# A change to a kernel

A Trainium2 kernel in raw Bass. Each change is traced through the code before it is run; then its result is given, and at the end why.

## The inputs

From the reference program:

~~~python
D_MODEL = 1024
BATCH = 1
SEQ = 256
DEPTH = 2
GRID_W = 64
CTX_LEN = 256
HEAD_DIM = 64
N_SLOTS = D_MODEL // HEAD_DIM
CONV_CH = D_MODEL // 2
CONV_W = 3
NA_HEADS = N_SLOTS // 2
NA_ROWS = 8
NA_COLS = 16
SWA_HEADS = N_SLOTS // 2
SWA_KV_HEADS = max(1, SWA_HEADS // 4)
SWA_WINDOW = 128
BLOCK = 128
DIFF_HEADS = N_SLOTS // 4
D_FF = 256 * math.ceil(8 * D_MODEL / 3 / 256)
N_EXPERTS = 8
TOP_K = 2
D_FF_EXPERT = D_FF // 2
ROPE_THETA = 10000.0
EPS = 1e-6
NEG = -1e30
N_EVEN = (DEPTH + 1) // 2
N_ODD = DEPTH // 2
NA_W = NA_HEADS * HEAD_DIM
EV_Q = 3 * CONV_CH + NA_W
EV_KV = 2 * NA_W
EV_OUT = CONV_CH + NA_W
C_Q = SWA_HEADS * HEAD_DIM
C_KV = SWA_KV_HEADS * HEAD_DIM
D_QK = DIFF_HEADS * 2 * HEAD_DIM
D_V = DIFF_HEADS * 2 * HEAD_DIM
OD_Q = C_Q + D_QK
OD_KV = 2 * C_KV + D_QK + D_V
OD_OUT = C_Q + D_V
NORM_EPS = 1e-6
D_FF_2 = 2816
CONV_CH_2 = 1024
CONV_WIDTH = 31
SSM_D_INNER = 1024
SSM_HEAD_DIM = 64
SSM_HEADS = SSM_D_INNER // SSM_HEAD_DIM
SSM_GROUPS = 2
def setup_inputs(seed=0):
    out = dict(first_inputs(seed))
    for name, value in second_inputs(seed + 1).items():
        if name != "x":
            out[name + "_2"] = value
    return out
def setup_inputs(seed=0):
    import zlib
    import numpy as np
    out = dict(_drawn_inputs(seed))
    spreads = {}
    factors = {'ev_q_g': 8.0,
     'ev_k_g': 8.0,
     'ev_rpb': 8.0,
     'od_cq_g': 8.0,
     'od_ck_g': 8.0,
     'od_sink': 8.0,
     'od_dq_g': 6.592,
     'od_dk_g': 3.808,
     'od_lam_q1': 2.892,
     'od_lam_k2': 4.086,
     'od_subln_g': 3.364,
     'conv_dw_b_2': 2.708,
     'conv_ln_b_2': 5.211,
     'ssm_conv_b_2': 3.173}
    for name, (base, spread) in spreads.items():
        noise = np.random.default_rng([zlib.crc32(name.encode()), seed]).standard_normal(out[name].shape)
        drawn = base * np.exp(spread * noise) if base else spread * noise
        out[name] = jnp.asarray(drawn.astype(out[name].dtype))
    for name, factor in factors.items():
        out[name] = (out[name] * factor).astype(out[name].dtype)
    return out
~~~

## The kernel

This version passes the check below. Parts that the changes do not touch are left out, as marked.

~~~python
from contextlib import ExitStack
import concourse.bass as bass
from concourse import mybir
import numpy as np
F32 = mybir.dt.float32
F32R = mybir.dt.float32r
ACT = mybir.ActivationFunctionType
ALU = mybir.AluOpType
AX = mybir.AxisListType
P = 128
TOK = 256
NT = TOK // P
D = 1024
KD = D // P
N = 512
# ... lines 16 to 51 left out
        self.eng, self.sem, self.plan, self.key, self.n = eng, sem, plan, key, 0
# ... lines 53 to 62 left out
def constants():
# ... lines 64 to 66 left out
    after = (i[:, None] > i[None, :]) * 1.0
# ... lines 68 to 73 left out
    before = np.broadcast_to((e[None, :] < e[:, None]).reshape(1, -1) * 1.0, (P, EXPERTS * EXPERTS))
# ... lines 75 to 89 left out
    dist = -np.maximum(rel, 0)
    dil = [np.where((rel >= 0) & (rel % d == 0) & (rel // d <= 128), 0.0, -1e30) for d in (1, 4, 16)]
    flat = lambda a: np.ascontiguousarray(np.asarray(a, np.float32).reshape(P, -1))
    return {
        "k_base": flat(base), "k_near": flat(near), "k_band": flat(band),
        "k_rope": flat(np.concatenate([ropec, ropes], 1)), "k_dist": flat(dist),
        "k_dil": flat(np.stack(dil, 1)),
    }
def program(nc, a, out, plan):
# ... lines 99 to 102 left out
    def sem(name):
        if name not in sems:
            sems[name] = ctx.enter_context(nc.semaphore(name))
        return sems[name]
# ... lines 107 to 114 left out
    xhi = sb("xhi", [P, KD, TOK], F32R)
# ... lines 116 to 122 left out
    ident, upto, after = kb[:, 0:P], kb[:, P:2 * P], kb[:, 2 * P:3 * P]
    pick_lat, pick_ctx = kb[:, 3 * P:4 * P], kb[:, 4 * P:5 * P]
    before = kb[:, 5 * P:5 * P + 64]
# ... lines 126 to 150 left out
    def region(prefix, **parts):
        inner = ExitStack()
        got = {}
        for name, (shape, dt) in parts.items():
            got[name] = inner.enter_context(nc.sbuf_tensor(f"{prefix}_{name}", shape, dt, align_bytes=128))
# ... lines 156 to 165 left out
    R_O = region("o", pl=([P, NT, OW], F32), pc=([P, NT, OW - OQ], F32), sq=([P, NT, QK], F32),
                 gain=([P, 4, HD], F32), qT=([P, 8, TOK], F32), kT=([P, 6, 2 * TOK], F32),
                 band=([P, NT, TOK], F32R), rope=([P, 2, NT, HD], F32), one=([P, P], F32R),
# ... lines 169 to 182 left out
    R_A = region("a", p=([P, NT, QKV], F32), qT=([P, 12, TOK], F32), kT=([P, 12, TOK], F32),
                 dist=([P, NT, TOK], F32R), dil=([P, 3, NT, TOK], F32R), slope=([P, 8, P], F32R),
                 one=([P, P], F32R))
    psum = [ctx.enter_context(nc.psum_tensor(f"bank{i}", [P, N], F32)) for i in range(8)]
    G, U, O, T = psum[0:2], psum[2:4], psum[4:6], psum[6:8]
# ... lines 188 to 222 left out
        def after(self, name):
            if not plan["dry"]:
                key, n = old[name]
                self.eng.wait_ge(sem(f"{key}_done"), n)
# ... lines 227 to 229 left out
    class Split:
# ... lines 231 to 281 left out
        def first(self):
            self.until = None
            for _ in range(2):
# ... lines 285 to 287 left out
    class Use:
# ... lines 289 to 292 left out
        def tile_by_tile(self, xh, xl, k0, kt, n, banks, start, stop, mark=False):
            cut = 1 if kt == 2 else 2
            for t, bank in enumerate(banks):
# ... lines 296 to 299 left out
                for j, (b0, b1) in enumerate(((0, cut), (cut, kt))):
# ... lines 301 to 303 left out
                    for k in range(b0, b1):
                        xk_h, xk_l = xh[:, k0 + k, tok], xl[:, k0 + k, tok]
                        w_h, w_l = whi[s][:, k - b0, 0:n], wlo[s][:, k - b0, 0:n]
                        nc.tensor.matmul(bank[:, 0:n], xk_h, w_h, start=start and k == 0, stop=False)
                        nc.tensor.matmul(bank[:, 0:n], xk_h, w_l, start=False, stop=False)
                        ins = nc.tensor.matmul(bank[:, 0:n], xk_l, w_h, start=False, stop=stop and k == kt - 1)
# ... lines 310 to 315 left out
        def unit(self, xh, xl, k0, kt, n, banks, start, stop):
# ... lines 317 to 319 left out
            for j, (b0, b1) in enumerate(((0, cut), (cut, kt))):
# ... lines 321 to 325 left out
                for t, bank in enumerate(banks):
                    for k in range(b0, b1):
# ... lines 328 to 332 left out
                        nc.tensor.matmul(bank[:, 0:n], xk_h, whi[s][:, wk, 0:n], start=first, stop=False)
                        ins = nc.tensor.matmul(bank[:, 0:n], xk_h, wlo[s][:, wk, 0:n], start=False,
                                               stop=last and xl is None)
                        if xl is not None:
                            ins = nc.tensor.matmul(bank[:, 0:n], xk_l, whi[s][:, wk, 0:n], start=False,
# ... lines 338 to 396 left out
    class FfnPe(Ffn):
# ... lines 398 to 405 left out
        def pair(self, n, former, also=None, later=None):
            self.eng.wait_ge(sem("silu_done"), self.pairs.at(0))
            self.s.unit(xhi, xlo, 0, 4, n, G, True, False)
# ... lines 409 to 412 left out
            self.s.unit(xhi, xlo, 4, 4, n, G, False, True)
            self.eng.wait_ge(sem("product_ready"), self.pairs.at(0))
            self.eng.wait_ge(sem("y_done"), self.ys.at(0))
            self.s.unit(xhi, xlo, 0, 4, n, U, True, False)
            if later:
                later()
            self.s.unit(xhi, xlo, 4, 4, n, U, False, True)
# ... lines 420 to 440 left out
    class FfnAct(Ffn):
# ... lines 442 to 454 left out
        def pair(self, n, former, tile, roots=None):
            def silu():
# ... lines 457 to 459 left out
                for t in range(NT):
                    ins = nc.scalar.activation(sg[:, t, 0:n], G[t][:, 0:n], ACT.Silu,
# ... lines 462 to 468 left out
        def down(self, f, post=None):
            ws = widths(f)
            last = len(spans(f // P)) - 1
            for c, banks in enumerate((O, U)):
                for n, _ in enumerate(spans(f // P)):
# ... lines 474 to 479 left out
    class FfnDve(Ffn):
# ... lines 481 to 509 left out
        def down(self, f, post=None):
            ws = widths(f)
            last = len(spans(f // P)) - 1
            for c, banks in enumerate((O, U)):
# ... lines 514 to 520 left out
                for n, _ in enumerate(spans(f // P)):
# ... lines 522 to 560 left out
        def after(self, *names):
            for name in names:
                if plan["dry"]:
                    continue
                key, n = old[name]
                self.eng.wait_ge(sem(f"{key}_done"), n)
    def blocks(cols_, order):
        return [b if isinstance(b, tuple) else (b, min(N, cols_ - b)) for b in (order or range(0, cols_, N))]
    def narrow_units(s, k, cols_, order):
        units = [n for _, n in blocks(cols_, order) for _ in range(k // P // 4)]
# ... lines 571 to 576 left out
    def project_pe(e, s, xs, cols_, tag, extra=None, order=None, by_tile=False):
        for i, (c, n) in enumerate(blocks(cols_, order)):
            if e.outs.n >= 3:
                e.eng.wait_ge(sem("out_done"), e.outs.n - 2)
            total = sum(k for _, _, k in xs)
            done = 0
            for xh, xl, k in xs:
                for k0 in range(0, k, 4):
                    banks = (G, U, O)[e.outs.n % 3]
# ... lines 586 to 593 left out
    def project_act(e, s, k, cols_, to, extra=None, post=None, order=None, scale=None, roots=None):
        narrow_units(s, k, cols_, order)
        for i, (c, n) in enumerate(blocks(cols_, order)):
            banks = (G, U, O)[e.outs.n % 3]
            def take():
                if post:
                    post(c // N, banks)
                    e.eng.sem_inc(sem("out_done"), 1)
# ... lines 602 to 607 left out
                ins.then_inc(sem("out_done"), 1)
            for u in range(k // P // 4):
                if post and c + N >= cols_ and u == k // P // 4 - 1:
                    s.last(lambda done: post(1, banks, done))
                    e.eng.sem_inc(sem("out_done"), 1)
# ... lines 613 to 617 left out
    def project_dve(e, s, k, cols_, extra=None, post=None, order=None):
        narrow_units(s, k, cols_, order)
        for i, (c, n) in enumerate(blocks(cols_, order)):
            banks = (G, U, O)[e.outs.n % 3]
# ... lines 622 to 648 left out
    def norm_banks(e, projection):
# ... lines 650 to 653 left out
        pairs = [G, U, O]
        pairs.pop(e.outs.n % 3)
        return pairs[0] + pairs[1]
    def norm_act(e, src, tag, scale, shift, *deps):
# ... lines 658 to 662 left out
        for k in range(KD):
            if k % 2 == 0:
                e.after(f"{tag}:xT{k // 2}")
            bank = banks[k // 2][:, (k % 2) * TOK:(k % 2) * TOK + TOK]
            bias = shift(k) if shift else 0.0
            e.put(nc.scalar.activation(xf[:, k, :], bank, ACT.Identity, bias=bias, scale=scale(k)),
# ... lines 669 to 676 left out
    def norm_dve(e, src, tag, to=None):
        hi, lo = to or (xhi, xlo)
# ... lines 679 to 700 left out
    def turn_banks(e, tag, posted):
# ... lines 702 to 704 left out
        return (G, U, O)[pair], T
# ... lines 706 to 723 left out
    def raw_act(e, s, tag, of, gain_, posted):
        banks = turn_banks(e, tag, posted)
        def high(t, half):
            e.after(f"{tag}:xT{t}{half}")
            for k in range(4):
                e.put(nc.scalar.activation(xhi[:, 4 * half + k, t * P:t * P + P], banks[t][half][:, k * P:k * P + P],
# ... lines 730 to 744 left out
    def raw_dve(e, s, tag, of, gain_, posted):
        banks = turn_banks(e, tag, posted)
        def low(t, half):
            e.after(f"{tag}:hi{t}{half}")
            for k in range(4):
                kk, tok = 4 * half + k, slice(t * P, t * P + P)
                e.put(nc.vector.scalar_tensor_tensor(out=xlo[:, kk, tok], in0=banks[t][half][:, k * P:k * P + P],
                                                     scalar=gain_(kk), in1=xhi[:, kk, tok].bitcast(F32),
# ... lines 753 to 811 left out
    def vector_columns_dve(e, st):
        e.after(f"vec cols_ps{st}")
        at = 0
        for p in ((0, 3), (1, 4))[st]:
            for row, _ in vec_sums(p):
# ... lines 817 to 862 left out
    def resid_half_dve(e, hh, tag, outs, c):
        e.after(tag + ":gate")
        e.eng.wait_ge(sem("out_done"), outs + c + 1)
# ... lines 866 to 873 left out
    def resid_dve(e, hh, tag, outs=None, banks=GATES):
        e.after(tag + ":gate")
        if outs is not None:
            e.eng.wait_ge(sem("out_done"), outs)
# ... lines 878 to 931 left out
    def late(l, st, chunk_, turn_=None):
# ... lines 933 to 948 left out
    def mod_chunk_pe(e, s):
        if e.outs.n >= 3:
            e.eng.wait_ge(sem("out_done"), e.outs.n - 2)
        bank = (G, U, O)[e.outs.n % 3][0]
        for k0 in (0, 4):
            s.unit(spad, None, k0, 4, N, [bank], k0 == 0, k0 == 4)
        e.outs.n += 1
    def column_products(bank, rows, chunks):
        for i in [4 * c + k for c in chunks for k in range(4)]:
            ins = nc.tensor.matmul(bank[:, 2 * i:2 * i + 2], rows[0:5, i * P:i * P + P], pick[0:5, :],
# ... lines 959 to 963 left out
    def mod_pe(e, s):
        e.after("spad")
        for n, c in enumerate(EARLY):
# ... lines 967 to 969 left out
            if n == 1:
                e.eng.wait_ge(sem("out_done"), 2)
# ... lines 972 to 976 left out
    def last_early_pe(e):
        e.eng.wait_ge(sem("out_done"), 4)
        e.put(column_products(EARLY_COLS[1], mr, EARLY[2:4]), "mod0:cols1")
        e.after("in_e0:x1")
    def late_pe(e, s, l, st):
        def turn_():
            e.eng.wait_ge(sem("out_done"), e.outs.n - 1)
# ... lines 984 to 986 left out
    def mod_chunk_act(e, s, c):
        bank = (G, U, O)[e.outs.n % 3][0]
# ... lines 989 to 992 left out
        def take():
            nc.scalar.activation(to, bank[0:4, :], ACT.Copy).then_inc(sem("out_done"), 1)
# ... lines 995 to 1005 left out
    def first_norm_act(e, half):
        banks = norm_banks(e, "first")
        scale, shift = modulated(0, 0, 0)
        e.after(f"mod0:{half}")
        for k in range(4 * half, 4 * half + 4):
            e.after(f"in_e0:xT{k // 2}")
            bank = banks[k // 2][:, (k % 2) * TOK:(k % 2) * TOK + TOK]
            e.put(nc.scalar.activation(xf[:, k, :], bank, ACT.Identity, bias=shift(k), scale=scale(k)), f"in_e0:xf{k}")
    def mod_chunk_dve(e, s):
        s.step()
        s.step()
        e.outs.n += 1
    def mod_columns_dve(e, i, gain, cols_, name, bank=None):
        e.after(cols_)
        e.link(nc.vector.tensor_copy(mod[:, 2 * i:2 * i + 2, :, :].rearrange("p a k s -> p (a k s)"),
                                     (bank or psum[7])[:, 0:32]))
        for st in range(2):
            e.link(nc.vector.scalar_tensor_tensor(out=scal[:, i, :, st], in0=mod[:, 2 * i + 1, :, st],
                                                  scalar=1.0, in1=gain, op0=ALU.add, op1=ALU.mult), name)
    def mod_dve(e, s):
        for n, c in enumerate(EARLY):
            mod_chunk_dve(e, s)
            if n == 0:
                params_dve(e)
            elif n == 1:
                norm_scaled_dve(e, h, "in_e0")
                early_columns_dve(e, 0)
            elif n == 2:
                cut_x(e, "in_e0", range(2), lambda b: f"in_e0:xf{2 * b + 1}")
        early_columns_dve(e, 1)
        cut_x(e, "in_e0", range(2, 4), lambda b: f"in_e0:xf{2 * b + 1}")
    def early_columns_dve(e, half):
        e.after(f"mod0:cols{half}")
        ks = slice(4 * half, 4 * half + 4)
        got = EARLY_COLS[half][:, 0:32].rearrange("p (a k s) -> p a k s", a=2, s=2)
        for i in range(2):
            e.link(nc.vector.tensor_copy(mod[:, i, ks, :], got[:, i, ks, :]))
        for st in range(2):
            e.link(nc.vector.scalar_tensor_tensor(out=scal[:, 0, ks, st], in0=mod[:, 1, ks, st], scalar=1.0,
                                                  in1=gain1(0)[:, ks], op0=ALU.add, op1=ALU.mult), f"mod0:{half}")
    def cut_pair(e, name, b, of=None):
        of = xf if of is None else of
        flat = lambda ap: ap[:, 2 * b:2 * b + 2, :].rearrange("p k t -> p (k t)")
        e.link(nc.vector.tensor_copy(flat(xhi), flat(of)))
        e.put(nc.vector.tensor_tensor(flat(xlo), flat(of), flat(xhi).bitcast(F32), ALU.subtract),
              (f"{name}:x{b}", f"{name}:x"))
    class Early:
        def __init__(self, tag, of, rows, turned, banks, scale, shift):
            self.tag, self.of, self.rows, self.turned = tag, of, rows, turned
            self.banks, self.scale, self.shift = banks, scale, shift
        def squares_act(self, e, t):
            e.put(nc.scalar.activation(self.rows(t), self.of[:, t, :], ACT.Square, scale=D ** -0.5,
                                       accum_out=row_root(t)), f"{self.tag}:ss{t}")
        def scaled_dve(self, e, t):
            e.after(f"{self.tag}:root{t}")
            e.put(nc.vector.tensor_scalar(self.rows(t), self.of[:, t, :], row_root(t), None, ALU.mult),
                  f"{self.tag}:xn{t}")
        def turn_pe(self, e, r):
            e.after(f"{self.tag}:xe0" if r else f"{self.tag}:xn1")
            e.put(turn_pairs(self.banks, self.rows, r * N), f"{self.tag}:xT{r}")
        def out_act(self, e, r):
            e.after(f"{self.tag}:xT{r}")
            for k in range(4):
                kk = 4 * r + k
                e.put(nc.scalar.activation(self.turned[:, kk, :], self.banks[k // 2][:, k % 2 * TOK:k % 2 * TOK + TOK],
                                           ACT.Identity, bias=self.shift(kk), scale=self.scale(kk)),
                      f"{self.tag}:xe{r}")
        def cut_dve(self, e, s, r):
            e.after(f"{self.tag}:xe{r}")
            e.eng.wait_ge(sem("w_used"), twice(s.used, 0))
            for b in (2 * r, 2 * r + 1):
                cut_pair(e, self.tag, b, self.turned)
    def modulated(i, st, layer):
        scal_, mod_ = (scal1, mod1) if layer else (scal, mod)
        return lambda k: scal_[:, i, k, st:st + 1], lambda k: mod_[:, 2 * i, k, st:st + 1]
    def cut_x(e, name, pairs, dep):
        for b in pairs:
            e.after(dep(b))
            cut_pair(e, name, b)
    prob = [tmp[:, i, 0:N] for i in range(2)]
# ... lines 1086 to 1091 stand in the diff
        def scores(i):
            it = items[i]
            if ready:
                ready(e, i)
            if i >= 2:
                e.eng.wait_ge(sem("exp_done"), base + i - 1)
            bank = SC[i % 2]
            n = it["n"]
            adds = it["adds"]
            nc_last = nc.tensor.matmul(bank[:, 0:n], it["q"], it["k"], start=True, stop=not adds)
            for j, (l_, r_) in enumerate(adds):
                nc_last = nc.tensor.matmul(bank[:, 0:r_.shape[-1]], l_, r_, start=False, stop=j == len(adds) - 1)
            nc_last.then_inc(sem("scores"), 1)
        def outputs(i):
            it = items[i]
            e.eng.wait_ge(sem("probT_done"), base + i + 1)
            if it.get("o_free"):
                it["o_free"](e)
            kt = it["n"] // P
            for k in range(kt):
                ins = nc.tensor.matmul(it["o"], probT[i % 2][:, k * P:k * P + P], it["v"][k],
                                       start=k == 0, stop=k == kt - 1)
            ins.then_inc(sem("out_ready"), 1)
        scores(0)
        for i in range(last):
            if i + 1 < last:
                scores(i + 1)
            e.eng.wait_ge(sem("exp_done"), base + i + 1)
            if i >= 2:
                e.eng.wait_ge(sem("probT_done"), base + i - 1)
            if turn:
                turn(e, i)
            for k in range(items[i]["n"] // P):
                ins = nc.tensor.transpose(PT[i % 2][:, k * P:k * P + P], prob[i % 2][:, k * P:k * P + P], ident)
            ins.then_inc(sem("prob_turned"), 1)
            if i >= 1:
                outputs(i - 1)
            if aside:
                aside(e, i)
        outputs(last - 1)
    def attn_dve(e, base, items, floor, *deps, every=None):
        e.after(*deps)
        def take(i):
            e.eng.wait_ge(sem("prob_turned"), base + i + 1)
            if i >= 2:
                e.eng.wait_ge(sem("out_ready"), base + i - 1)
            n = items[i]["n"]
            nc.vector.tensor_copy(probT[i % 2][:, 0:n], PT[i % 2][:, 0:n]).then_inc(sem("probT_done"), 1)
        for i, it in enumerate(items):
            e.eng.wait_ge(sem("scores"), base + i + 1)
            col = negm[:, i:i + 1]
            if floor and floor(i) is not None:
                e.link(nc.vector.tensor_reduce(col, SC[i % 2][:, 0:it["n"]], AX.X, ALU.max, negate=True))
                nc.vector.tensor_tensor(col, col, floor(i), ALU.min).then_inc(sem("max_done"), 1)
            else:
                nc.vector.tensor_reduce(col, SC[i % 2][:, 0:it["n"]], AX.X, ALU.max, negate=True)\
                    .then_inc(sem("max_done"), 1)
            if i >= 1:
                take(i - 1)
            if every:
                every(i)
        take(len(items) - 1)
    def attn_act(e, base, items, also=None):
        for i, it in enumerate(items):
            if also:
                also(i)
            e.eng.wait_ge(sem("max_done"), base + i + 1)
            if i >= 2:
                e.eng.wait_ge(sem("prob_turned"), base + i - 1)
            nc.scalar.activation(prob[i % 2][:, 0:it["n"]], SC[i % 2][:, 0:it["n"]], ACT.Exp,
                                 bias=negm[:, i:i + 1], accum_out=den[:, i:i + 1]).then_inc(sem("exp_done"), 1)
    def paired(ap, half):
        return ap.rearrange("p (j s d) -> p j s d", s=2, d=HD)[:, :, half, :]
    def over(col_ap, heads, width):
        return col_ap.rearrange("p (h o) -> p h o", o=1).broadcast_to([P, heads, width])
    p_e, qT, kT, cT = R_E["p"], R_E["qT"], R_E["kT"], R_E["cT"]
    NA_H = 8
    def odd_queries(st, block):
        c = 1536 + block % 2 * TOK
        return p_e[:, st, block // 2, c:c + TOK]
# ... lines 1172 to 1223 left out
        both = p_e[:, st, t, 1536:2560].rearrange("p (a h d) -> p a h d", a=2, d=HD)
# ... lines 1225 to 1241 left out
    def even_ctx_dve(e, i, outs):
        if i < NT:
            if i == 0:
                e.eng.wait_ge(sem("out_done"), outs)
# ... lines 1246 to 1261 left out
    def even_lat_act(e, i, outs):
# ... lines 1263 to 1268 left out
        if i in (6, 7):
            if i == 6:
                e.eng.wait_ge(sem("out_done"), outs + 3)
            even_squares_act(e, 0, i - 6)
    def even_ctx_act(e, i, outs):
        if i == 4:
            even_q_out(e, 0, T)
        if i == 6:
            e.eng.wait_ge(sem("out_done"), outs + 3)
# ... lines 1278 to 1286 left out
        if i == 19:
            even_q_out(e, 1, (G, U, O)[(outs + 10) % 3])
# ... lines 1289 to 1294 left out
    def even_ctx_pe(e, i):
# ... lines 1296 to 1308 left out
        if i == 4:
            e.after("convT0", "qk_e:1")
            e.put(turn_pairs(T, rows_(1), 2048), "kT_ps1")
            e.eng.wait_ge(sem("out_done"), e.outs.n - 1)
            e.put(turn_pairs((G, U, O)[(e.outs.n + 1) % 3], rows_(1), 1536), "qT_ps1")
# ... lines 1314 to 1340 left out
    def conv_tile_dve(e, st, b, to=None, gate=None):
# ... lines 1342 to 1383 left out
    pl, pc, sq, gain, qTo, kTo, band, rope, unit_, gcos, gsin = (
        R_O[n] for n in ("pl", "pc", "sq", "gain", "qT", "kT", "band", "rope", "one", "gcos", "gsin"))
# ... lines 1386 to 1392 left out
    def odd_out_pe(e, s, k0):
        for c, banks in enumerate((G, U)):
            s.unit(xhi, xlo, k0, 4, N, banks, k0 == 0, k0 == 4)
# ... lines 1396 to 1398 left out
    def odd_out_act(e, s):
        for c, banks in enumerate((G, U)):
            def take():
                for t in range(NT):
                    ins = nc.scalar.activation(y[:, t, c * N:c * N + N], banks[t][:, :], ACT.Copy)
                ins.then_inc(sem("out_done"), 1)
# ... lines 1405 to 1472 left out
    def odd_keys_pool(e):
        quad = lambda ap: ap.rearrange("p (h a b c) -> p h a b c", a=2, b=2, c=16)
        e.after("sq_k1")
        for t in range(NT):
# ... lines 1477 to 1486 left out
            for hd, n, _ in K_PARTS:
# ... lines 1488 to 1510 left out
    def odd_q_act(e, i, outs):
# ... lines 1512 to 1516 left out
        if i == 4:
            e.eng.wait_ge(sem("out_done"), outs + 2)
            for t in range(NT):
                e.put(nc.scalar.activation(sq[:, t, 0:OQ], pl[:, t, 0:OQ], ACT.Square), f"sq_q{t}")
    def odd_q_dve(e, s, i, outs):
# ... lines 1522 to 1526 left out
        if i == 4:
            e.after("odd tables")
            e.eng.wait_ge(sem("out_done"), outs + 2)
# ... lines 1530 to 1538 left out
    def odd_k_act(e, i, outs):
        if i == 0:
            e.eng.wait_ge(sem("out_done"), outs)
# ... lines 1542 to 1547 left out
        if i == 4:
            e.eng.wait_ge(sem("out_done"), outs + 2)
# ... lines 1550 to 1606 left out
    def key_banks(e):
        pairs = [G, U, O]
        pairs.pop((e.outs.n - 1) % 3)
        return pairs
    def odd_k_pe(e):
        twins, diffs = key_banks(e)
        e.eng.wait_ge(sem("out_done"), e.outs.n - 1)
# ... lines 1614 to 1626 left out
        e.eng.wait_ge(sem("out_done"), e.outs.n)
# ... lines 1628 to 1721 left out
    def diff_scale_dve(e, half, t):
        r = den[:, W_END + 8 * half:W_END + 8 * half + 8].rearrange("p (h i t) -> p h i t", i=2, t=NT)
        for i, to in enumerate((diff_head(half, t), diff_other[half][:, t * 2 * P:t * 2 * P + 2 * P])):
            bank = psum[4 + 2 * half + t][:, :].rearrange("p (h i d) -> p h i d", h=2, i=2)
            e.link(nc.vector.tensor_tensor(two_heads(to), bank[:, :, i, :],
# ... lines 1727 to 1771 left out
    UNITS = [(2, 2, n) for n in widths(FE) for _ in range(PER_PAIR)] + \
        [(min(2, kt), max(0, kt - 2), N) for _ in range(2) for _, kt in EXPERT_SPANS]
# ... lines 1774 to 1782 left out
    def router_pe(e):
        for k in range(KD):
            e.after(f"moe:xf{k}")
            for t in range(NT):
                ins = nc.tensor.matmul(G[t][:, 0:EXPERTS], xf[:, k, t * P:t * P + P],
# ... lines 1788 to 1814 left out
    def router_dve(e):
        e.after("logits")
        for t in range(NT):
            e.link(nc.vector.tensor_copy(logits[:, t, :], G[t][:, 0:EXPERTS]))
# ... lines 1819 to 1868 left out
    def select_pe(e, i):
        banks = G
# ... lines 1871 to 1879 left out
    def gather_pe(e, i, r):
        n = wide(i) * P
        for banks, rows in ((G, xmhi), (T, xmlo)):
# ... lines 1883 to 1889 left out
    def gather_act(e, i, r):
        w = wide(i)
        e.after(f"moe_ps{i}{r}")
        for banks, x_ in ((G, xhi), (T, xlo)):
# ... lines 1894 to 1897 left out
    def select_act(e, i):
        e.after(f"sel_ps{i}")
        for j in range(wide(i)):
            bank = G[j]
            e.put(nc.scalar.activation(share[:, j:j + 1], bank[:, TOK:TOK + 1], ACT.Copy))
            e.put(nc.scalar.activation(selT[:, i % 2, j, :], bank[:, 0:TOK], ACT.Copy), f"selT{i}")
    def sum_banks(i):
        return [(G[1], O[1]), (U[1], T[1])]
    def scatter_pe(e, i):
        w = wide(i)
        e.after(f"selT{i}")
        for c in range(2):
            for t in range(NT):
                bank = sum_banks(i)[c][t]
                for j in range(w):
                    for part in (ohi, olo):
                        first = j == 0 and part is ohi and i == DENSE
                        last = j == w - 1 and part is olo and i == EXPERTS - 1
                        ins = nc.tensor.matmul(bank[:, :], selT[:, i % 2, j, t * P:t * P + P],
                                               part[:, j, c * N:c * N + N], start=first, stop=last)
        e.put(ins, f"scattered{i}")
    def experts_pe(e, f):
# ... lines 1920 to 1929 left out
        follow(e, s, "moe_c")
        for i in range(EXPERTS):
            w = wide(i)
            former = None
            for j, n in enumerate(widths(FE)):
# ... lines 1935 to 1937 left out
                s.unit(xhi, xlo, 0, 4, n, G[:w], True, False)
# ... lines 1939 to 1943 left out
                s.unit(xhi, xlo, 4, 4, n, G[:w], False, True)
# ... lines 1945 to 1948 left out
                s.unit(xhi, xlo, 0, 4, n, U[:w], True, False)
                s.unit(xhi, xlo, 4, 4, n, U[:w], False, True)
# ... lines 1951 to 1982 left out
    def experts_act(e, f):
        s = f.s
        def turned_hi(i, n, tile):
            def work():
                e.eng.wait_ge(sem("turned"), f.pairs.at(0))
                for hi_, _, bank in turned_views(i, n, tile):
                    ins = nc.scalar.activation(hi_, bank, ACT.Copy)
# ... lines 1990 to 1992 left out
        for i in range(EXPERTS):
            w = wide(i)
            former = None
            for j, n in enumerate(widths(FE)):
                def silu():
                    e.eng.wait_ge(sem("product_ready"), f.pairs.at(0))
                    for t in range(w):
                        ins = nc.scalar.activation(sg[:, t, 0:n], G[t][:, 0:n], ACT.Silu)
# ... lines 2001 to 2025 left out
    def experts_dve(e, f):
        s = f.s
        def turned_lo(i, n, tile):
            def work():
                e.eng.wait_ge(sem("turned_hi"), f.pairs.at(0))
                for hi_, lo_, bank in turned_views(i, n, tile):
                    ins = nc.vector.tensor_tensor(lo_, bank, hi_.bitcast(F32), ALU.subtract)
# ... lines 2033 to 2177 left out
    def early_conv_act(e, i, outs):
        if i in (4, 5):
            e.eng.wait_ge(sem("out_done"), outs + 2)
# ... lines 2181 to 2216 left out
    def xbc_pe(e):
        e.eng.wait_ge(sem("out_done"), e.outs.n)
# ... lines 2219 to 2233 left out
    def head_pe(e):
        e.after("head hi", "head lo")
        for t in range(NT):
            for k in range(KD):
                tok = slice(t * P, t * P + P)
                for x_, w_ in ((xhi, headhi), (xhi, headlo), (xlo, headhi)):
                    ins = nc.tensor.matmul(T[t][:, 0:SSM_H], x_[:, k, tok], w_[:, k, :],
                                           start=k == 0 and w_ is headhi and x_ is xhi,
# ... lines 2242 to 2261 left out
    def early_conv_dve(e, i, outs, taps):
        if i in (6, 8):
# ... lines 2264 to 2266 left out
            e.eng.wait_ge(sem("out_done"), outs + 3 + half)
# ... lines 2268 to 2270 left out
        if i >= 9:
            for _ in range(TAPS_BESIDE):
# ... lines 2273 to 2320 left out
    def conf_dve(e, taps):
        for _ in taps:
# ... lines 2323 to 2365 left out
    def early_ssm_act(e):
# ... lines 2367 to 2370 left out
        e.eng.wait_ge(sem("out_done"), e.outs.n)
# ... lines 2372 to 2405 left out
    def ssm_pe(e):
# ... lines 2407 to 2425 left out
        def diagonal(i):
            c, quad_ = i // 4, i % 4
            bank = psum[4 + 2 * c + quad_ // 2]
            for j in range(4):
                hd = quad_ * 4 + j
                ins = nc.tensor.matmul(bank[:, (hd % 8) * HD:(hd % 8) * HD + HD], mt[i % 2][:, j, :],
# ... lines 2432 to 2533 left out
    p_a, qTa, kTa, dist, dil, slope, one = (R_A[n] for n in ("p", "qT", "kT", "dist", "dil", "slope", "one"))
# ... lines 2535 to 2538 left out
    def dilated_items():
        items = []
        for t in range(NT):
            for g in range(3):
                for hd in range(8):
                    n = (t + 1) * P
                    b = g * 4 + hd // 2
                    items.append(dict(
                        n=n, q=dilated_query(b, hd % 2)[:, t * P:t * P + P], k=kTa[:, b, 0:n],
                        adds=[(slope[:, hd, :], dist[:, t, 0:n]), (one[:, :], dil[:, g, t, 0:n])],
# ... lines 2549 to 2564 left out
    def dil_act(e, i):
        if i == 1:
            loaded(e, "dil0", 2)
            e.put(nc.scalar.activation(flat3(dist[:, :, :]), stage_d[:, 0:N], ACT.Copy))
            e.put(nc.scalar.activation(one[:, :], ident, ACT.Copy))
# ... lines 2570 to 2587 left out
    def dil_pe(e, i):
        if 1 <= i <= 6:
            r = i - 1
            e.eng.wait_ge(sem("out_done"), e.outs.n - 1)
# ... lines 2592 to 2659 left out
    def context_conv_pe(e, s):
        third = (G, U, O)[(e.outs.n + 2) % 3]
# ... lines 2662 to 2672 left out
    def context_conv_act(e, i, outs):
        if i == 1:
            conv_u_act(e, 1, (G, U, O)[(outs + 2) % 3])
# ... lines 2676 to 2688 left out
    def ff0_pe(e, s):
        FF0.banks = (G, U, O)[(e.outs.n + 2) % 3]
# ... lines 2691 to 2700 left out
    def ff0_act(e, i, outs):
        FF0.banks = (G, U, O)[(outs + 2) % 3]
# ... lines 2703 to 2708 left out
    FF1 = Early("ff1", hc, lambda t: R_F["xn"][:, t, :], R_F["xe"], G, *modulated(1, 1, 0))
    IN_O0 = Early("in_o0", h, lambda t: R_F["xn"][:, t, :], R_F["xe"], G, *modulated(0, 0, 1))
# ... lines 2711 to 2721 left out
        st = int(x is IN_O0)
# ... lines 2723 to 2740 left out
    with ctx:
        block = ctx.enter_context(nc.Block())
        @block.sync
        def _(sp):
# ... lines 2745 to 2749 left out
            for _ in range(2):
# ... lines 2751 to 2762 left out
                    sp.wait_ge(sem("dve_done"), n)
# ... lines 2764 to 2778 left out
            if STAGES == 4:
                for _ in range(2):
# ... lines 2781 to 2785 left out
                    sp.wait_ge(sem("dve_done"), n)
# ... lines 2787 to 2789 left out
        def _(g):
# ... lines 2791 to 2832 left out
        def _(act):
# ... lines 2834 to 2861 left out
            if on(3):
                act.sem_inc(sem("out_done"), 2)
# ... lines 2864 to 2908 left out
        def _(dve):
# ... lines 2910 to 2925 left out
            e.eng.wait_ge(sem("out_done"), e.outs.n)
# ... lines 2927 to 2950 left out
                    dense_mod_dve(e, f, st)
                    s.with_(None)
                    resid_dve(e, src, f"res_f{st}")
            if on(3):
                e.outs.n += 2
                for st, n in enumerate((OW, OW - OQ)):
                    s.with_(lambda i, outs=e.outs.n: odd_k_dve(e, i, outs) if st else odd_q_dve(e, s, i, outs))
                    project_dve(e, s, D, n, order=OD_ORDER[st])
                s.with_(None)
                odd_k_take(e)
                attn_dve(e, ATT0[2], W_ITEMS + D_ITEMS, odd_floor, every=odd_every_dve(e, ATT0[2]))
                expert_shapes(s, 4)
                diff_out_dve(e, s, ATT0[2])
                for _ in range(2):
                    s.step()
                e.outs.n += 2
                resid_dve(e, h, "res_o", e.outs.n)
            if on(4):
                moe_norm_dve(e)
                cut_x(e, "moe_c", range(4), lambda b: f"moe:xf{2 * b + 1}")
                router_dve(e)
                experts_dve(e, f)
                resid_dve(e, h, "res_m", banks=(psum[0], psum[6]))
            if on(5):
                roots = lambda tag: lambda: e.after(f"{tag}:root0", f"{tag}:root1")
                raw_dve(e, s, "a0", "res_m", lambda k: gain_b2(0, 0)[:, k:k + 1], None)
                dense(f, post_dve(e, "ra0", 0), roots("a0"))
                raw_dve(e, s, "in_h", "ra0", lambda k: gain_b2(0, 2)[:, k:k + 1], "ffn")
                taps = conv_taps_dve(e)
                s.with_(lambda i, outs=e.outs.n: early_conv_dve(e, i, outs, taps))
                project_dve(e, s, D, HYB - SSM_H, order=HY_ORDER)
                s.with_(None)
                conf_dve(e, taps)
                ssm_dve(e)
                norm_dve(e, y, "ssm", (R_G2["x2hi"], R_G2["x2lo"]))
                rh = post_dve(e, "rh", 1)
                project_dve(e, s, 2 * D, D, post=lambda c, banks, done=None: rh(c, banks, done) if done
                            else e.link(rh(c, banks)))
            if on(6):
                for i, (tag, l, g_, of, posted) in enumerate((("a1", 0, 4, "rh", "proj"), ("b0", 1, 0, "ra1", "ffn"))):
                    raw_dve(e, s, tag, of, lambda k: gain_b2(l, g_)[:, k:k + 1], posted)
                    dense(f, post_dve(e, "r" + tag, 2 + i), roots(tag))
                raw_dve(e, s, "in_at", "rb0", lambda k: gain_b2(1, 2)[:, k:k + 1], "ffn")
                project_dve(e, s, D, QKV)
                every, raw_take = dil_every(e, ATT0[4])
                attn_dve(e, ATT0[4], A_ITEMS, None, every=every)
                raw_take(5)
                merge_dve(e, ATT0[4])
                cut_x(e, "cat_a", range(2), lambda b: f"att_a:oT{b}")
                rat = post_dve(e, "rat", 4)
                project_dve(e, s, D // 2, D, post=lambda c, banks, done=None: rat(c, banks, done) if done
                            else e.link(rat(c, banks)))
                raw_dve(e, s, "b1", "rat", lambda k: gain_b2(1, 4)[:, k:k + 1], "proj")
                dense(f, post_dve(e, "rb1", 5), roots("b1"))
                resid2_dve(e, "rb1", 1, 1)
        @block.tensor
        def _(pe):
            e = Engine(pe, "pe")
            s = Use(pe)
            f = FfnPe(pe, s)
            pe.sem_inc(sem("turned"), 1)
            setup_pe(e)
            mod_pe(e, s)
            for st in range(2):
                follow(e, s, f"in_e{st}")
                if st == 0:
                    s.needs[2] = lambda: last_early_pe(e)
                chunks = late_pe(e, s, 0, st)
                def also(i):
                    if st == 0 and i == 4:
                        e.after("in_e1:xe1")
                    chunks(i)
                    if st:
                        even_ctx_pe(e, i)
                    elif i in (1, 2):
                        IN_E1.turn_pe(e, i - 1)
                project_pe(e, s, [(xhi, xlo, KD)], 6 * N, f"in_e{st}", also, EV_ORDER)
            e.eng.wait_ge(sem("out_done"), e.outs.n)
            for st in range(2):
                def ready(e, i):
# ... lines 3031 to 3036 stand in the diff
                follow(e, s, f"cat_e{st}")
                extra = (context_conv_pe, ff0_pe)[st](e, s)
                project_pe(e, s, [(xhi, xlo, KD)], D, f"out_e{st}", extra)
            if on(2):
                e.eng.wait_ge(sem("out_done"), e.outs.n)
                for st in range(2):
                    follow(e, s, f"ff{st}")
                    dense_mod_pe(e, f, st)
                    resid_pe(e, f"res_f{st}", (pick_lat, pick_ctx)[st], 1)
            if on(3):
                e.outs.n += 2
                e.after("in_o0:xe1")
                for st, n in enumerate((OW, OW - OQ)):
                    follow(e, s, f"in_o{st}")
                    def also(i):
                        if st:
                            odd_q_pe(e, i)
                            if i == 1:
                                s.needs[4] = lambda: odd_lat_pe(e)
                        elif i == 0:
                            pe.wait_ge(sem("y_done"), f.ys.n)
                        elif i in (2, 3):
                            IN_O1.turn_pe(e, i - 2)
                    project_pe(e, s, [(xhi, xlo, KD)], n, f"in_o{st}", also, OD_ORDER[st])
                odd_k_pe(e)
                attn_pe(e, ATT0[2], W_ITEMS + D_ITEMS, odd_ready, "ckT", "qoT1", "band", "dkT", turn=odd_turn_pe,
                        aside=odd_aside_pe)
                follow(e, s, "cat_o")
                odd_out_pe(e, s, 0)
                odd_out_pe(e, s, 4)
# ... lines 3067 to 3074 stand in the diff
                raw_pe(e, s, "a0", "res_m", None)
                dense(f)
                raw_pe(e, s, "in_h", "ra0", "ffn")
                project_pe(e, s, [(xhi, xlo, KD)], HYB - SSM_H, "in_h", lambda i: early_conv_pe(e, i), HY_ORDER)
                conf_pe(e)
                ssm_pe(e)
                norm_pe(e, "ssm")
                e.after("ssm:x")
                project_pe(e, s, [(xhi, xlo, KD), (R_G2["x2hi"], R_G2["x2lo"], KD)], D, "out_h", by_tile=True)
            if on(6):
                for tag, of, posted in (("a1", "rh", "proj"), ("b0", "ra1", "ffn")):
                    raw_pe(e, s, tag, of, posted)
                    dense(f)
                raw_pe(e, s, "in_at", "rb0", "ffn")
                project_pe(e, s, [(xhi, xlo, KD)], QKV, "in_at", lambda i: dil_pe(e, i))
# ... lines 3090 to 3095 stand in the diff
                raw_pe(e, s, "b1", "rat", "proj")
                dense(f)
def kernel(**inputs):
    import concourse.bacc as bacc
    from concourse.bass_utils import run_bass_kernel_spmd as run
    arrays = {k: np.ascontiguousarray(v) for k, v in inputs.items()}
    arrays.update(constants())
    rows, width = TOK // 64, 64
    r, c = np.arange(rows), np.arange(width)
    dr = np.clip(np.arange(rows)[None, :] - r[:, None] + 7, 0, 14)
    dc = np.clip(c[None, :] - c[:, None] + 15, 0, 30)
    laid = arrays["ev_rpb"][0][:, dr[:, None, :, None], dc[None, :, None, :]]
    laid = laid.reshape(8, NT, P, TOK).transpose(0, 2, 1, 3)
    arrays["k_rpb"] = np.ascontiguousarray(laid.reshape(8, P, NT * TOK))
    def build(plan):
        nc = bacc.Bacc("TRN2", target_bir_lowering=False, num_devices=1)
        aps = {k: nc.dram_tensor(f"in_{k}", v.shape, mybir.dt.from_np(v.dtype), kind="ExternalInput").ap()
               for k, v in arrays.items()}
        o = nc.dram_tensor("out_0", (1, TOK, D), F32, kind="ExternalOutput").ap()
        program(nc, aps, o, plan)
        return nc
    plan = {"old": {}, "dry": True, "stop": STOP}
    build(plan)
    plan = {"old": plan["new"], "dry": False, "stop": STOP}
    nc = build(plan)
    res = run(nc, [{f"in_{k}": v for k, v in arrays.items()}], core_ids=[0])
    return res.results[0]["out_0"]
~~~

## The check

Each version is built for the chip and then run in the instruction-level simulator with its race detector on. The run must end, and the outputs must be finite and agree with the reference within bounds. A version can fail by a data race, a semaphore race, a deadlock, NaN or inf, wrong values, a read of memory that it has not written, or a refusal by the build. The simulator fills memory that was never written with NaN and refuses most reads of bytes that still belong to an earlier tile.

## Change 1, to the kernel above

~~~diff
--- before.py
+++ after.py
@@ -1086,6 +1086,9 @@
     probT = [tmp[:, i, N:2 * N] for i in range(2)]
     SC, PT = psum[0:2], psum[2:4]
     ITEM = Count()
+    def unread_pe(bank, lhs, rhs, n):
+        for _ in range(n):
+            nc.tensor.matmul(bank[:, 0:N], lhs, rhs, start=True, stop=True)
     def attn_pe(e, base, items, ready, *deps, turn=None, aside=None):
         e.after(*deps)
         last = len(items)
@@ -3031,6 +3034,7 @@
                     if st == 0 and i % NT == 0:
                         e.after(f"bias{i // NT}")
                 e.eng.wait_ge(sem("out_done"), e.outs.n)
+                unread_pe(psum[0], xhi[:, 0, 0:P], xhi[:, 0:2, :].rearrange("p k t -> p (k t)"), 0 if st else 12)
                 attn_pe(e, ATT0[st], E_ITEMS[st], ready, f"qT{st}", "kT0", "kT1", "qT1", f"convT{st}", f"convU{st}",
                         f"odd zeros{st}")
                 heads_out_pe(e, f"att_e{st}")
@@ -3067,8 +3071,12 @@
                 loaded(e, "gates1")
                 resid_pe(e, "res_o", None, 0)
             if on(4):
+                e.eng.wait_ge(sem("out_done"), e.outs.n - 1)
+                unread_pe(G[0], xhi[:, 0, 0:P], xhi[:, 0:2, :].rearrange("p k t -> p (k t)"), 20)
                 norm_pe(e, "moe")
                 router_pe(e)
+                e.after("moe_c:x")
+                unread_pe(G[0], xhi[:, 0, 0:P], xhi[:, 0:2, :].rearrange("p k t -> p (k t)"), 42)
                 experts_pe(e, f)
                 resid_pe(e, "res_m", None, 1, banks=(psum[0], psum[6]))
             if on(5):
@@ -3090,6 +3098,7 @@
                 e.eng.wait_ge(sem("out_done"), e.outs.n)
                 attn_pe(e, ATT0[4], A_ITEMS, lambda e, i: e.after(f"raw{i // 8 - 2}") if i % 8 == 0 and i >= 16
                         else None, "dilqk2", "dilqk5", "masks", "qa last zeros")
+                unread_pe(psum[0], one[:, :], dist[:, :, :].rearrange("p t k -> p (t k)"), 24)
                 heads_out_pe(e, "att_a", lambda t: tmp[:, 1, :] if t else raw_out(0))
                 follow(e, s, "cat_a", 2)
                 project_pe(e, s, [(xhi, xlo, KD // 2)], D, "out_a", by_tile=True)
~~~

### Trace

1. The diff, hunk by hunk.
 - Hunk 1 adds `unread_pe`: n matmuls of 512 columns, each `start=True, stop=True`, into one bank. It has no wait and no increment.
 - Hunk 2, even attention at st 0: 12 of them into `psum[0]`, reading `xhi[:, 0:2]`.
 - Hunk 3, stage 4: a wait on `out_done` for `e.outs.n - 1` and 20 into `G[0]`; after `router_pe`, a wait on `moe_c:x` and 42 more into `G[0]`.
 - Hunk 4: 24 into `psum[0]` after the dilated attention, reading `one` and `dist`.

2. Operand legality. `xhi` is F32R [P, KD, 256]; `xhi[:, 0:2, :]` flattens to 512 contiguous columns and `xhi[:, 0, 0:P]` is a 128-column stationary. The output is 512 fp32 = 2048 bytes, exactly one bank. `dist` is F32R [P, 2, 256], also 512 columns, and `one` is [P, P] F32R. All have 128 partitions. Nothing here breaks a TensorE rule; this closes.

3. Hunk 2. Does anything in `psum[0]` still have a reader? `G = psum[0:2]`. With four early chunks the counter is 4; if each even projection adds 6 blocks and 4 late chunks, context starts at 14. ACT then takes context queries by `even_q_out(e, 1, (G, U, O)[(outs + 10) % 3])` at i == 19, and (14 + 10) % 3 = 0 is G. PE writes that pair at `"qT_ps1"`. The new matmuls wait only for `out_done`, while the wait on `"qT1"` sits inside `attn_pe`, after them. Whether the last `out_done` increment follows this ACT read depends on `Split`, whose body is left out. This remains a possible overwrite, not a proved one.

4. Hunk 3, first burst. `odd_out_pe` uses G and then U, and `odd_out_act` evacuates G first, incrementing `out_done` once per pair. Assuming the two omitted PE count updates match DVE's `e.outs.n += 2`, `e.outs.n - 1` means G was evacuated. What bank `resid_pe(e, "res_o", None, 0)` uses (`GATES`) is not printed, so no finding rests on it. `xhi` is only read, and it was filled for `cat_o`.

5. Hunk 3, second burst. Who reads `G[0]` after the router? `router_pe` writes `G[t][:, 0:EXPERTS]` for t = 0 and 1 over k = 0..7. DVE then runs `e.after("logits")` and, at t = 0, `nc.vector.tensor_copy(logits[:, t, :], G[t][:, 0:EXPERTS])`. That reads columns 0..7 of `psum[0]`. The burst writes columns 0..511 of the same bank, all partitions.

6. Does `e.after("moe_c:x")` cover that read? DVE's order in stage 4 is `moe_norm_dve(e)`, then `cut_x(e, "moe_c", range(4), ...)`, then `router_dve(e)`. `cut_pair` puts the name `moe_c:x` on its subtraction. The last of these, b = 3, comes before the first instruction of `router_dve`. The named count is therefore reached with the logits copy not yet issued. It proves `xhi` is ready for the burst's operands, and says nothing of the later read of `G[0]`.

7. Could something else order them? PE's own sequence is router matmuls, the wait on `moe_c:x`, then 42 matmuls, with no printed wait between. The copy cannot precede the `logits` signal, which comes from the router's matmuls. On the printed lines, once those end, PE may start the burst at once while DVE is only waking on `logits`. On the printed lines: No wait separates burst from copy in either direction. The Trainium skill's PSUM page says a TensorE write and a VectorE access to one bank and quadrant at once raise a collision, and asks for semaphore guards by bank. Moreover `start=True` overwrites the logits themselves, so tile 0's routing may use `xhi` products. The suspicion becomes a likely fault.

8. Hunk 4. Is SC[0] still read? `attn_pe` ends in `outputs(last - 1)`, which waits for `probT_done` at `base + last`. That follows `prob_turned` of the last item, before which PE waited for `exp_done` of it, so every ACT and DVE read of the score banks is over. Later use of `dist` and `one` is a read; their writes precede `masks`, judging by the dependency. Output items' `it["o"]` banks are left out, so a live output in `psum[0]` cannot be excluded, but score writes to that bank up to item 46 make it unlikely.

9. Weighing. Hunk 3's second burst likely conflicts with `router_dve`'s copy out of `G[0]`, with no ordering seen, on printed lines alone. Hunk 2 carries a possible conflict of the same kind earlier, over the context queries. Corrupted routing would be a consequence, but the unordered PSUM access is what the race detector meets first. No added wait asks for a count later than what its engine already produces, so a deadlock is not indicated. The forecast is a data race.

Verdict before the run: it fails with a data race (chance of passing: 4 in 100).

### Result

The version failed with a data race.

~~~text
PsumBankConflict: PSUM bank conflict (core 0): PE WRITE(bank0) and the earlier Activation READ(bank0) both use PSUM bank 0, partitions 0-31, and nothing orders them: the earlier instruction is Activation instruction #175 and engine PE is only synchronized with Activation instructions through #173.
Prior Instruction I-2407 : ACT Activation wait:S[dve_done]>=52 out=[dt.float32@e_qT_set+256:[[2048, 64], [512, 2], [1, 256]]] in=[dt.float32@bank0_set:[[512, 64], [1, 512]], 0, 1, 0] func=ActivationFunctionType.Copy  update:S[act_done]++1
Current Instruction I-11897 :  PE Matmult wait:S[out_done]>=24 out=[dt.float32@bank0_set:[[512, 128], [1, 512]]] in=[dt.float32r@xhi_set:[[2048, 128], [1, 512]], dt.float32r@xhi_set:[[2048, 128], [1, 128]]] start_tensor_calc=True stop_tensor_calc=True tile_size=(128, 128) tile_position=(0, 0) 
~~~

## Trying a fix

Step 3 of the trace found it: `out_done` at 24 (4 + 10 + 10) omits ACT #175, I-2407, the copy from `bank0` to `e_qT`; I-11897 overwrites that bank, PE knowing ACT only through #173. The burst needs the waits `attn_pe` makes. Step 7's burst needs a named logits copy, if nothing in the left-out lines of `router_pe` orders it.

~~~diff
--- before.py
+++ after.py
@@ -1819,5 +1819,5 @@
         e.after("logits")
         for t in range(NT):
-            e.link(nc.vector.tensor_copy(logits[:, t, :], G[t][:, 0:EXPERTS]))
+            e.link(nc.vector.tensor_copy(logits[:, t, :], G[t][:, 0:EXPERTS]), "logits out")
         for t in range(NT):
             ranks_dve(e, logits[:, t, :], rank[:, t, :])
@@ -3035,4 +3035,5 @@
                         e.after(f"bias{i // NT}")
                 e.eng.wait_ge(sem("out_done"), e.outs.n)
+                e.after(f"qT{st}", "kT0", "kT1", "qT1", f"convT{st}", f"convU{st}", f"odd zeros{st}")
                 unread_pe(psum[0], xhi[:, 0, 0:P], xhi[:, 0:2, :].rearrange("p k t -> p (k t)"), 0 if st else 12)
                 attn_pe(e, ATT0[st], E_ITEMS[st], ready, f"qT{st}", "kT0", "kT1", "qT1", f"convT{st}", f"convU{st}",
@@ -3076,5 +3077,5 @@
                 norm_pe(e, "moe")
                 router_pe(e)
-                e.after("moe_c:x")
+                e.after("moe_c:x", "logits out")
                 unread_pe(G[0], xhi[:, 0, 0:P], xhi[:, 0:2, :].rearrange("p k t -> p (k t)"), 42)
                 experts_pe(e, f)
~~~

The first burst now follows the same names that let `attn_pe` write `psum[0]`, so the query copies are over. The second follows both logits copies, which wait only for the router's matmuls, so no cycle forms. Naming an existing link should add no increment. The main risk is left-out code: DVE may already write `xhi` for `cat_e0` during the first burst, or `router_dve` may read `G[0]` again. These leave the odds moderately good. Chance of passing: 66 in 100.

The patched version passed the check.

The pass confirms the order for the 12 matmuls; the patched version was not run on a chip. It cures the race but over-orders: one wait, likely `"qT1"`, would do, and the burst now also waits for names that need not guard `psum[0]`. "Step 7's burst needs a named logits copy" guesses at left-out `router_pe` lines; no run tested that edit alone. "wait only for the router's matmuls" leaves out DVE's own order: it runs `moe_norm_dve` and `cut_x` before the copies.

## Why change 1 failed

The rule comes from the message and the Trainium skill's PSUM page: accesses by two engines to one bank and quadrant need a semaphore. Before the change, the wait that covers the query copies, judging by its name `"qT1"`, stood at the head of `attn_pe`, before `scores(0)`, the first write to `SC[0]`. A chip could be harmed: a matmul with `start=True` can overwrite queries not yet copied, or collide with the read (not run).

The trace in hindsight. The outcome was forecast rightly, but by a pair that no run reported: step 7 decided it on `G[0]` after the router. Step 3 had the real pair, with the right count and bank, but left it as "a possible overwrite, not a proved one", resting on `Split`; the message proves it.

Step 7's "No wait separates burst from copy in either direction" stays unproven. An order may lie in the left-out rest of `router_pe`, which step 7 did not name as left out. The failing run stopped at the earlier burst, and the patched version added a wait there, so neither run tests the claim.

Step 9 is false in what "the race detector meets first": the even attention burst was met first. Its "on printed lines alone" overlooks the same left-out lines.

Step 4 rested on left-out count updates and step 8 on left-out banks; the pass reports no conflict there.

To carry over. When PE writes to a PSUM bank are placed ahead of a call whose first lines hold the waits, check which of those waits protected the bank's last reader, and whether the remaining counter's increment comes after that read.
